# A change to a kernel

A Trainium2 kernel in Tile. Each change is traced through the code before it is run; then its result is given, and at the end why.

## The inputs

From the reference program:

~~~python
D_MODEL = 1024
BATCH = 1
SEQ = 1024
DEPTH = 2
N_EVEN = (DEPTH + 1) // 2
N_ODD = DEPTH // 2
A_WIDTH = D_MODEL // 2
A_EXPAND = 128
A_HEADS = A_WIDTH // A_EXPAND
A_DK = A_EXPAND
A_DV = A_WIDTH // A_HEADS
A_CHUNK = 64
B_WIDTH = D_MODEL - A_WIDTH
B_GROUPS = 4
B_GROUP_DIM = B_WIDTH // B_GROUPS
B_CHUNK = 128
C_HEADS = 16
C_HEAD_DIM = D_MODEL // C_HEADS
C_ROT_DIM = C_HEAD_DIM // 4
ROPE_THETA = 500000.0
C_BRANCHES = ((128, 1), (512, 4), (2048, 16))
C_BLOCK = 128
D_FF = 4 * D_MODEL
EPS = 1e-6
EVEN_IN = 4 * A_WIDTH + 2 * B_WIDTH
ODD_IN = 3 * D_MODEL
kernel_name = "hybrid_hgrn2_gmlp_dilated_attn"
F32 = jnp.float32
_drawn_inputs = setup_inputs
def setup_inputs(seed: int = 0) -> dict:
    key = jax.random.key(seed)
    ks = jax.random.split(key, 20)
    def nrm(k, shape, scale):
        return jax.random.normal(k, shape, F32) * scale
    def gain(k, shape):
        return 1.0 + 0.05 * jax.random.normal(k, shape, F32)
    return {
        'x': nrm(ks[0], (BATCH, SEQ, D_MODEL), 1.0),
        'positions': jnp.broadcast_to(jnp.arange(SEQ, dtype=jnp.int32), (BATCH, SEQ)),
        'norm_mix_pre': gain(ks[1], (DEPTH, D_MODEL)),
        'norm_mix_post': gain(ks[2], (DEPTH, D_MODEL)),
        'norm_ffn_pre': gain(ks[3], (DEPTH, D_MODEL)),
        'norm_ffn_post': gain(ks[4], (DEPTH, D_MODEL)),
        'w_in_even': nrm(ks[5], (N_EVEN, D_MODEL, EVEN_IN), D_MODEL ** -0.5),
        'lb_table': nrm(ks[6], (DEPTH + 1, A_WIDTH), 0.5),
        'a_norm': gain(ks[7], (N_EVEN, A_WIDTH)),
        'b_ln_g': gain(ks[8], (N_EVEN, B_WIDTH)),
        'b_ln_b': nrm(ks[9], (N_EVEN, B_WIDTH), 0.02),
        'b_ws': nrm(ks[10], (N_EVEN, B_GROUPS, B_CHUNK, B_CHUNK), B_CHUNK ** -0.5),
        'b_bias': 1.0 + nrm(ks[11], (N_EVEN, B_GROUPS, B_CHUNK), 0.1),
        'w_out_even': nrm(ks[12], (N_EVEN, A_WIDTH + B_WIDTH, D_MODEL), (A_WIDTH + B_WIDTH) ** -0.5),
        'w_in_odd': nrm(ks[13], (N_ODD, D_MODEL, ODD_IN), D_MODEL ** -0.5),
        'w_out_odd': nrm(ks[14], (N_ODD, D_MODEL, D_MODEL), D_MODEL ** -0.5),
        'w_ff1': nrm(ks[15], (DEPTH, D_MODEL, D_FF), D_MODEL ** -0.5),
        'w_ff2': nrm(ks[16], (DEPTH, D_FF, D_MODEL), D_FF ** -0.5),
    }
def setup_inputs(seed=0):
    import zlib
    import numpy as np
    out = dict(_drawn_inputs(seed))
    spreads = {}
    factors = {'lb_table': 3.307, 'a_norm': 2.676, 'b_ln_g': 3.73, 'b_ln_b': 8.0}
    for name, (base, spread) in spreads.items():
        noise = np.random.default_rng([zlib.crc32(name.encode()), seed]).standard_normal(out[name].shape)
        drawn = base * np.exp(spread * noise) if base else spread * noise
        out[name] = __import__('jax').numpy.asarray(drawn.astype(out[name].dtype))
    for name, factor in factors.items():
        out[name] = (out[name] * factor).astype(out[name].dtype)
    return out
~~~

## The kernel

This version passes the check below. Parts that the changes do not touch are left out, as marked.

~~~python
from contextlib import ExitStack
import concourse.bass as bass
import concourse.tile as tile
from concourse import mybir
F32 = mybir.dt.float32
F32R = mybir.dt.float32r
I32 = mybir.dt.int32
U8 = mybir.dt.uint8
AF = mybir.ActivationFunctionType
OP = mybir.AluOpType
PSUM = bass.MemoryType.PSUM
DRAM = bass.MemoryType.DRAM
P = 128
D = 1024
S = 1024
NT = S // P
NK = D // P
FF = 4096
EPS = 1e-6
WPN = 12288
ROPE_INV = [500000.0 ** (-j / 8.0) for j in range(8)]
LN2_8 = 8.0 * 0.6931471805599453
LN3_8 = 8.0 * 1.0986122886681098
GELU_C = 0.044715
GELU_S = 0.7978845608028654
NEG = -1.0e30
class Trunk:
    def __init__(self, ctx, tc, a, out):
        self.tc, self.nc, self.a, self.out = tc, tc.nc, a, out
        self.ctx = ctx
        nc = self.nc
        self.cp = ctx.enter_context(tc.tile_pool(name="const", bufs=1))
        self.rawp = ctx.enter_context(tc.tile_pool(name="raw", bufs=3))
        self.ps = ctx.enter_context(tc.tile_pool(name="ps", bufs=1, space=PSUM))
        self.dp = ctx.enter_context(tc.tile_pool(name="dram", bufs=1, space=DRAM))
        self.smp = ctx.enter_context(tc.tile_pool(name="small", bufs=6))
        self.HT = self.cp.tile([P, 2, NK, S], F32R, name="HT")
        self.WP = self.cp.tile([P, WPN], F32R, name="WP")
        self.wpos, self.wn, self.wlive = 0, 0, {}
        self.x1 = self.dp.tile([S, D], F32, name="x1")
        self.x2 = self.dp.tile([S, D], F32, name="x2")
        self.x3 = self.dp.tile([S, D], F32, name="x3")
        self.oTd = self.dp.tile([D, S], F32, name="oTd")
        self.late = []
    def after(self, n, fn):
        self.late.append([n, fn])
    def tick(self):
        run = []
        for e in self.late:
            e[0] -= 1
            if e[0] <= 0:
                run.append(e)
        for e in run:
            self.late.remove(e)
            e[1]()
    def flush(self):
        while self.late:
            self.tick()
    def mm_bank(self):
        return self.ps.tile([P, 512], F32, name="mm", tag="mm", bufs=3)
    def tr_bank(self, dt=F32):
        return self.ps.tile([P, 512], dt, name="tr", tag="tr", bufs=2)
    def a_bank(self):
        return self.ps.tile([P, 512], F32, name="pa", tag="pa", bufs=2)
    def b_bank(self):
        return self.ps.tile([P, 512], F32, name="pb", tag="pb", bufs=1)
    def small(self, n=1, dt=F32, nm="s"):
        return self.smp.tile([P, n], dt, name=f"{nm}{n}", tag=f"{nm}{n}")
    def walloc(self, n):
        al = 1536 if n % 1024 else 1024
        first = -(-self.wpos // al)
        for i in range(WPN // al):
            s = (first + i) * al % WPN
            e = s + n
            if not any(a < e and s < b for a, b in self.wlive.values()):
                break
        else:
            raise AssertionError("no room for weights")
        r = self.WP[:, s:e]
        self.wn += 1
        self.wlive[self.wn] = (s, e)
        self.wpos = e
        return r, self.wn
    def wfree(self, *ws):
        for w in ws:
            for key in w[1]:
                del self.wlive[key]
    def load_piece(self, hi, lo, srcs, n):
        nc = self.nc
        raw = self.rawp.tile([P, 512], F32, name="raw", tag="raw")[:, :n]
        m = n // len(srcs)
        for i, src in enumerate(srcs):
            nc.sync.dma_start(raw[:, i * m:(i + 1) * m], src)
        nc.scalar.activation(hi, raw, AF.Copy)
        nc.vector.tensor_tensor(lo, raw, hi.bitcast(F32), op=OP.subtract)
    def load_cols(self, w, segs, width, ks=range(0, NK, 2), buf=None):
        res = self.load_cols_lazy(w, segs, width, ks, buf)
        for _ in res[2]:
            pass
        return res
# ... lines 101 to 126 left out
    def load_rows(self, w, r0):
        res, keys = [], []
        for c in range(0, D, 512):
            b, key = self.walloc(1024)
            self.load_piece(b[:, :512], b[:, 512:], [w[r0:r0 + P, c:c + 512]], 512)
            res.append((b[:, :512], b[:, 512:]))
            keys.append(key)
        return res, keys
    def mm3(self, out, lh, ll, rh, rl, start, stop):
        nc = self.nc
        nc.tensor.matmul(out, lh, rh, start=start, stop=False)
        nc.tensor.matmul(out, lh, rl, start=False, stop=False)
        nc.tensor.matmul(out, ll, rh, start=False, stop=stop)
    def gemm_nat(self, t, w, c0, width, o=None):
        if o is None:
            o = self.mm_bank()[:, :width]
        ts = slice(t * P, (t + 1) * P)
        for k in range(NK):
            self.mm3(o, self.HT[:, 0, k, ts], self.HT[:, 1, k, ts],
                     w[0][k][0][:, c0:c0 + width], w[0][k][1][:, c0:c0 + width], k == 0, k == NK - 1)
        return o
    def gemm_tr(self, half, w, c0):
        bank = self.mm_bank()
        ts = slice(half * 512, half * 512 + 512)
        for k in range(NK):
            self.mm3(bank, w[0][k][0][:, c0:c0 + P], w[0][k][1][:, c0:c0 + P],
                     self.HT[:, 0, k, ts], self.HT[:, 1, k, ts], k == 0, k == NK - 1)
        return bank
    def rstd(self, ss, n, eps, dim):
        V = self.nc.vector
        t = self.small(n, nm="rt")
        V.tensor_scalar(t, ss, 1.0 / dim, eps, op0=OP.mult, op1=OP.add)
        i = self.small(n, I32, nm="ri")
        V.tensor_scalar(i, t.bitcast(I32), 1, None, op0=OP.logical_shift_right)
        y = self.small(n, I32, nm="rj")
        V.tensor_scalar(y, i, -1.0, float(0x5f3759df), op0=OP.mult, op1=OP.add)
        return self.newton(t, y.bitcast(F32), n, 3)
    def rstd_act(self, ss, n, eps, dim):
        t = self.small(n, nm="rt")
        self.nc.vector.tensor_scalar(t, ss, 1.0 / dim, eps, op0=OP.mult, op1=OP.add)
        y = self.small(n, nm="ry")
        self.nc.scalar.activation(y, t, AF.Abs_reciprocal_sqrt)
        return self.newton(t, y, n, 1)
    def newton(self, t, y, n, steps):
        V = self.nc.vector
        for _ in range(steps):
            z = self.small(n, nm="rz")
            if n == 1:
                V.tensor_scalar(z, t, y, y, op0=OP.mult, op1=OP.mult)
            else:
                V.tensor_tensor(z, y, y, op=OP.mult)
                V.tensor_tensor(z, z, t, op=OP.mult)
            V.tensor_scalar(z, z, -0.5, 1.5, op0=OP.mult, op1=OP.add)
            y2 = self.small(n, nm="rw")
            V.tensor_tensor(y2, y, z, op=OP.mult)
            y = y2
        return y
    def to_HT(self, t, parts):
        nc = self.nc
        ts = slice(t * P, (t + 1) * P)
        for b in range(2):
            tr = self.tr_bank()
            for j in range(4):
                nc.tensor.transpose(tr[:, j * P:(j + 1) * P], parts[4 * b + j], self.ident)
            tv = tr.rearrange("p (k t) -> p k t", k=4)
            hi = self.HT[:, 0, 4 * b:4 * b + 4, ts]
            nc.scalar.activation(hi, tv, AF.Copy)
            nc.vector.tensor_tensor(self.HT[:, 1, 4 * b:4 * b + 4, ts], tv, hi.bitcast(F32), op=OP.subtract)
    def prenorm(self, x, h, g):
        nc = self.nc
        ss = self.small(nm="ss")
        nc.scalar.activation(h, x, AF.Square, accum_out=ss)
        r = self.rstd_act(ss, 1, EPS, D)
        nc.vector.scalar_tensor_tensor(h, x, r, g, op0=OP.mult, op1=OP.mult)
    def h_to_HT(self, t, h):
        self.to_HT(t, [h[:, k * P:(k + 1) * P] for k in range(NK)])
    def row(self, pool, src, n, tag):
        r = pool.tile([P, n], F32, name=tag, tag=tag, bufs=1)
        self.nc.sync.dma_start(r, bass.AP(tensor=src.tensor, offset=src.offset, ap=[[0, P], [1, n]]))
        return r
    def consts(self):
        nc, cp = self.nc, self.cp
        self.ident = cp.tile([P, P], F32, name="ident")
        self.identr = cp.tile([P, P], F32R, name="identr")
        with ExitStack() as c:
            tp = c.enter_context(self.tc.tile_pool(name="tmpc", bufs=1, reuse_waits="tile"))
            d = tp.tile([P, P], I32, name="d")
            nc.gpsimd.iota(d, pattern=[[1, P]], base=0, channel_multiplier=-1)
            df = tp.tile([P, P], F32, name="df")
            nc.vector.tensor_copy(df, d)
            nc.vector.tensor_scalar(self.ident, df, 0.0, None, op0=OP.is_equal)
            nc.vector.tensor_scalar(self.identr, df, 0.0, None, op0=OP.is_equal)
    def rope_tables(self, tp):
        nc = self.nc
        pos = tp.tile([8, P], I32, name="pos")
        nc.sync.dma_start(pos, self.a["positions"].rearrange("o (t p) -> (o t) p", p=P))
        posf = tp.tile([8, P], F32, name="posf")
# ... lines 224 to 226 left out
        pc = tp.tile([P, 8], F32, name="pc")
        nc.vector.tensor_copy(pc, pt[:, :8])
        inv = tp.tile([P, 8], F32, name="inv")
        for j in range(8):
            nc.vector.memset(inv[:, j:j + 1], ROPE_INV[j])
        ang = tp.tile([P, 8, 8], F32, name="ang")
        nc.vector.tensor_tensor(ang, pc[:, :, None].to_broadcast([P, 8, 8]),
                                inv[:, None, :].to_broadcast([P, 8, 8]), op=OP.mult)
        n = tp.tile([P, 8, 8], F32, name="nrot")
# ... lines 236 to 242 left out
        ab = tp.tile([P, 8, 8], F32, name="ab")
# ... lines 244 to 246 left out
        self.cos2 = self.cp.tile([P, 8, 16], F32, name="cos2")
        self.sin2 = self.cp.tile([P, 8, 16], F32, name="sin2")
# ... lines 249 to 252 left out
    def consts0(self, pool):
        nc, a = self.nc, self.a
        with ExitStack() as c:
            tp = c.enter_context(self.tc.tile_pool(name="tmp0", bufs=1, reuse_waits="tile"))
            lt = tp.tile([12, P], F32, name="lt")
# ... lines 258 to 260 left out
            lb = tp.tile([P, 3, 4], F32, name="lb")
            nc.vector.tensor_copy(lb.rearrange("p d h -> p (d h)"), lp[:, :12])
            mx = tp.tile([P, 4], F32, name="lmx")
# ... lines 264 to 271 left out
            self.fc1 = pool.tile([P, 4], F32, name="fc1")
            self.fc0 = pool.tile([P, 4], F32, name="fc0")
            nc.vector.tensor_scalar(self.fc1, mx, -0.5, 0.5, op0=OP.mult, op1=OP.add)
            nc.vector.tensor_tensor(self.fc0, mx, self.fc1, op=OP.add)
            si = tp.tile([P, P], I32, name="si")
            ti = tp.tile([P, P], I32, name="ti")
            nc.gpsimd.iota(si, pattern=[[0, P]], base=0, channel_multiplier=1)
            nc.gpsimd.iota(ti, pattern=[[1, P]], base=0, channel_multiplier=0)
            xi = tp.tile([P, P], I32, name="xi")
            nc.vector.tensor_tensor(xi, si, ti, op=OP.bitwise_xor)
            xf = tp.tile([P, P], F32, name="xf")
            nc.vector.tensor_copy(xf, xi)
            gt = tp.tile([P, P], F32, name="gt")
            nc.vector.tensor_tensor(gt, ti, si, op=OP.is_gt)
            self.masks = pool.tile([P, 8, P], U8, name="masks")
            gs = []
            for l in range(7):
                g = tp.tile([P, P], F32, name=f"g{l}")
# ... lines 290 to 297 left out
            ge = tp.tile([P, P], F32, name="ge")
            nc.vector.tensor_tensor(ge, gt, self.ident, op=OP.add)
            nc.vector.tensor_scalar(ge, ge, 0.5, None, op0=OP.mult)
            self.wsT = pool.tile([P, 4, P], F32, name="wsT")
            ws = tp.tile([P, 4, P], F32, name="ws")
# ... lines 303 to 308 left out
            bs = tp.tile([4, P], F32, name="bs")
# ... lines 310 to 312 left out
            self.bsT = pool.tile([P, 4], F32, name="bsT")
# ... lines 314 to 318 left out
    def layer0_mix(self):
# ... lines 320 to 322 left out
        with ExitStack() as c:
            pl = c.enter_context(tc.tile_pool(name="l0", bufs=1, reuse_waits="tile"))
            oa = pl.tile([P, NT, 512], F32, name="oa")
            ob = pl.tile([P, NT, 512], F32, name="ob")
            plc = c.enter_context(tc.tile_pool(name="l0c", bufs=1, reuse_waits="tile"))
            with ExitStack() as c2:
                pn = c2.enter_context(tc.tile_pool(name="n0", bufs=2, reuse_waits="tile"))
                g = self.row(pn, a["norm_mix_pre"][0], D, "gpre")
                for t in range(NT):
                    x = pn.tile([P, D], F32, name="x")
                    nc.sync.dma_start(x, a["x"][0, t * P:(t + 1) * P, :])
                    h = pn.tile([P, D], F32, name="h")
# ... lines 335 to 339 left out
            with ExitStack() as c3:
                self.rope_tables(c3.enter_context(tc.tile_pool(name="tmpr", bufs=1, reuse_waits="tile")))
            pl2 = c.enter_context(tc.tile_pool(name="l0b", bufs=1, reuse_waits="tile"))
# ... lines 343 to 363 left out
            for n, (kind, c0) in enumerate(blocks):
# ... lines 365 to 371 left out
                for t in range(NT):
                    x = self.gemm_nat(t, cur, 0, 256)
                    if kind == "b":
                        if half == 0:
                            sums[t] = pl2.tile([P, 2], F32, name="bsum", tag="bsum", bufs=NT)
# ... lines 377 to 380 left out
                    elif kind == "u":
                        u = pl2.tile([P, 256], F32, name="u", tag="u", bufs=2)
                        self.gelu2(pl2, u, x)
                        nc.gpsimd.tensor_tensor(ob[:, t, cs], ob[:, t, cs], u, op=OP.mult)
                    else:
                        if half == 0:
                            self.onorm(pl2, oa[:, t])
                        th = pl2.tile([P, 256], F32, name="th", tag="th", bufs=2)
                        nc.scalar.activation(th, x, AF.Tanh, scale=0.5)
                        nc.vector.scalar_tensor_tensor(th, th, 1.0, x, op0=OP.add, op1=OP.mult)
                        nc.gpsimd.tensor_tensor(oa[:, t, cs], oa[:, t, cs], th, op=OP.mult)
                        if half == 1:
                            self.after(2, lambda t=t: self.to_HT(
                                t, [oa[:, t, k * P:(k + 1) * P] for k in range(4)] +
                                [ob[:, t, k * P:(k + 1) * P] for k in range(4)]))
# ... lines 396 to 398 left out
    def gelu2(self, pool, out, x, accum=None):
        nc = self.nc
        n = x.shape[-1]
        z = pool.tile([P, n], F32, name="gz", tag="gz", bufs=2)
        nc.scalar.activation(z, x, AF.Square)
        nc.vector.scalar_tensor_tensor(z, z, 1.0 / GELU_C, x, op0=OP.add, op1=OP.mult)
        nc.scalar.activation(z, z, AF.Tanh, scale=GELU_S * GELU_C)
        nc.vector.scalar_tensor_tensor(out, z, 1.0, x, op0=OP.add, op1=OP.mult, accum_out=accum)
    def gmlp_norm(self, pool, o, sums):
        nc = self.nc
        mu = self.small(nm="mu")
        nc.vector.tensor_tensor(mu, sums[:, 0:1], sums[:, 1:2], op=OP.add)
        nc.vector.tensor_scalar(mu, mu, -1.0 / 512, None, op0=OP.mult)
        vn = pool.tile([P, 512], F32, name="vn", tag="vn", bufs=3)
        ss = self.small(nm="ss")
        nc.scalar.activation(vn, o, AF.Square, bias=mu, accum_out=ss)
        r = self.rstd(ss, 1, 4.0 * EPS, 512)
        nc.vector.tensor_scalar(vn, o, mu, r, op0=OP.add, op1=OP.mult)
        nc.gpsimd.tensor_tensor(vn, vn, self.lng, op=OP.mult)
        nc.gpsimd.tensor_tensor(vn, vn, self.lnb, op=OP.add)
        return vn
    def gmlp_mix(self, o, vn):
        nc = self.nc
        tr = self.tr_bank()
        for g in range(4):
            nc.tensor.matmul(tr[:, g * P:(g + 1) * P], self.wsT[:, g], vn[:, g * P:(g + 1) * P],
                             start=True, stop=True)
        nc.vector.tensor_tensor(o.rearrange("p (g c) -> p g c", g=4), tr.rearrange("p (g c) -> p g c", g=4),
                                self.bsT[:, :, None].to_broadcast([P, 4, P]), op=OP.add)
    def onorm(self, pool, o):
        nc = self.nc
        ss = self.small(4, nm="ss")
        junk = pool.tile([P, 512], F32, name="vn", tag="vn", bufs=3)
        for h in range(4):
            nc.scalar.activation(junk[:, h * P:(h + 1) * P], o[:, h * P:(h + 1) * P], AF.Square,
                                 accum_out=ss[:, h:h + 1])
        r = self.rstd(ss, 4, EPS, P)
        ov = o.rearrange("p (h v) -> p h v", h=4)
        nc.vector.tensor_tensor(ov, ov, r[:, :, None].to_broadcast([P, 4, P]), op=OP.mult)
        nc.gpsimd.tensor_tensor(o, o, self.anr, op=OP.mult)
    def hgrn(self, pool, h, b, fps, qps, oa, state):
        nc = self.nc
        hs = slice(h * P, (h + 1) * P)
        F = pool.tile([P, 512], F32, name="hf", tag="hf", bufs=2)
        K = pool.tile([P, 512], F32, name="hk", tag="hk", bufs=2)
        Q = pool.tile([P, 512], F32, name="hq", tag="hq", bufs=2)
        A = pool.tile([P, 512], F32, name="hA", tag="hA", bufs=2)
        tot = pool.tile([P, 512], F32, name="htot", tag="htot", bufs=2)
        nc.gpsimd.memset(A, 0.0)
        nc.scalar.activation(F, fps, AF.Tanh, scale=0.5)
        nc.vector.tensor_scalar(F, F, self.fc1[:, h:h + 1], self.fc0[:, h:h + 1], op0=OP.mult, op1=OP.add)
        nc.vector.tensor_scalar(K, F, -1.0, 1.0, op0=OP.mult, op1=OP.add)
        nc.scalar.activation(Q, qps, AF.Tanh, scale=0.5)
        nc.vector.scalar_tensor_tensor(Q, Q, 1.0, qps, op0=OP.add, op1=OP.mult)
        def scores(level):
            pa = self.a_bank()
            for c in range(4):
                cs = slice(c * P, (c + 1) * P)
                nc.tensor.matmul(pa[:, cs], K[:, cs], Q[:, cs], start=True, stop=True)
            nc.vector.copy_predicated(A.rearrange("p (c t) -> p c t", c=4),
                                      self.masks[:, level][:, None, :].to_broadcast([P, 4, P]),
                                      pa.rearrange("p (c t) -> p c t", c=4))
# ... lines 461 to 476 left out
        tr = self.tr_bank()
# ... lines 478 to 480 left out
        Kn = pool.tile([P, 512], F32, name="hkn", tag="hkn", bufs=2)
        nc.scalar.activation(Kn, tr, AF.Copy)
        po = self.b_bank()
        for c in range(4):
# ... lines 485 to 489 left out
            if 4 * b + c < NT - 1:
                st = self.tr_bank()
                nc.tensor.matmul(st[:, :P], Kn[:, cs], v, start=True, stop=True)
                new = pool.tile([P, P], F32, name="hst", tag="hst", bufs=3)
# ... lines 494 to 500 left out
    def attn_mask(self, pool):
        G = self.nc.gpsimd
        self.maskd = self.dp.tile([P, S], F32, name="maskd")
        n = 256
        for c0 in range(0, S, n):
            x = pool.tile([P, D], F32, name="x", tag="x")
# ... lines 507 to 515 left out
            G.tensor_tensor(M, M, t, op=OP.add)
            G.tensor_scalar(M, M, -1.0, 0.0, op0=OP.add, op1=OP.max)
            self.nc.vector.tensor_scalar(e, d, 15, None, op0=OP.bitwise_and)
            G.tensor_scalar(t, e, 0, None, op0=OP.is_equal)
# ... lines 520 to 526 left out
            G.tensor_tensor(t, t, u, op=OP.add)
            G.dma_start(self.maskd[:, c0:c0 + n], t)
    def load_pair(self, w, p, ks=range(0, NK, 2)):
        return self.load_cols_lazy(w, [x * D + p * P for x in range(3)], P, ks)
    def layer1_mix(self):
        nc, a, tc = self.nc, self.a, self.tc
        with ExitStack() as c:
            pl = c.enter_context(tc.tile_pool(name="l1", bufs=2, reuse_waits="tile"))
            self.M = pl.tile([P, S], F32, name="amask", bufs=1)
            nc.sync.dma_start(self.M, self.maskd)
            self.QT, self.KT, self.VT = {}, {}, {}
            self.ready = -1
            gemm = self.qkv_stream(pl)
            busy = True
            for need in self.attn_stream(pl):
                while self.ready < need:
                    next(gemm)
                if busy:
                    busy = next(gemm, None) is not None
            assert not busy
    def qkv_stream(self, pl):
        w = self.a["w_in_odd"][0]
        wcur = self.wnext
        late = []
        for g in range(8 * NT):
            p, t = divmod(g, NT)
            if t == 0:
                self.KT[p] = pl.tile([P, 3, S], F32R, name="KT")
                self.VT[p] = pl.tile([P, NT, 2, P], F32R, name="VT")
                if p < 7:
                    wnext = self.load_pair(w, p + 1)
                else:
                    wnext = self.load_cols_lazy(self.a["w_out_odd"][0], [0], 256)
            o = self.mm_bank()[:, :384]
            ts = slice(t * P, (t + 1) * P)
            for k in range(NK):
                self.mm3(o, self.HT[:, 0, k, ts], self.HT[:, 1, k, ts], *wcur[0][k], k == 0, k == NK - 1)
                if k % 4 == 1:
                    next(wnext[2], None)
                if k == 4:
                    if late:
                        late.pop()()
                yield True
            late.append(self.qkv(pl, g, o))
            if t == NT - 1:
                self.wfree(wcur)
                wcur = wnext
        for _ in range(4):
            yield True
        late.pop()()
        self.wout = [wcur, self.load_cols(self.a["w_out_odd"][0], [256], 256)]
    def qkv(self, pl, g, o):
        nc = self.nc
        p, t = divmod(g, NT)
        VT, KT = self.VT[p], self.KT[p]
        nat = pl.tile([P, 4, 64], F32, name="nat")
        nc.scalar.activation(nat.rearrange("p a b -> p (a b)"), o[:, :256], AF.Copy)
        v = o[:, 256:384].rearrange("p (h d) -> p h d", h=2)
        nc.scalar.activation(VT[:, t, :, 0:64], v, AF.Copy)
        nc.vector.tensor_tensor(VT[:, t, :, 64:128], v, VT[:, t, :, 0:64].bitcast(F32), op=OP.subtract)
        ra = pl.tile([P, 4, 16], F32, name="ra")
        rb = pl.tile([P, 4, 16], F32, name="rb")
        G = nc.gpsimd
        G.tensor_tensor(ra, nat[:, :, 0:16], self.cos2[:, t][:, None, :].to_broadcast([P, 4, 16]), op=OP.mult)
        G.tensor_tensor(rb[:, :, 0:8], nat[:, :, 8:16], self.sin2[:, t, 0:8][:, None, :].to_broadcast([P, 4, 8]), op=OP.mult)
        G.tensor_tensor(rb[:, :, 8:16], nat[:, :, 0:8], self.sin2[:, t, 8:16][:, None, :].to_broadcast([P, 4, 8]), op=OP.mult)
        G.tensor_tensor(nat[:, :, 0:16], ra, rb, op=OP.add)
        SQ = pl.tile([P, 4, 64], F32R, name="SQ")
        SK = pl.tile([P, 2, 2, 64], F32R, name="SK")
        SL = pl.tile([P, 2, 64], F32R, name="SL")
        qn, kn = nat[:, 0:2], nat[:, 2:4]
        nc.scalar.activation(SQ[:, 0::3], qn, AF.Copy)
        nc.vector.tensor_tensor(SQ[:, 1:3], qn, SQ[:, 0::3].bitcast(F32), op=OP.subtract)
        nc.scalar.activation(SK[:, :, 0], kn, AF.Copy)
        nc.scalar.activation(SK[:, :, 1], kn, AF.Copy)
        nc.vector.tensor_tensor(SL, kn, SK[:, :, 0].bitcast(F32), op=OP.subtract)
        def turn():
            QT = pl.tile([P, 2, P], F32R, name="QT", bufs=4)
            tr = self.tr_bank(F32R)
            for x in range(2):
                nc.tensor.transpose(tr[:, x * P:(x + 1) * P], SQ[:, 2 * x:2 * x + 2].rearrange("p a b -> p (a b)"), self.identr)
            nc.scalar.activation(QT.rearrange("p a b -> p (a b)"), tr[:, :256], AF.Copy)
            tr = self.tr_bank(F32R)
            for x in range(2):
                nc.tensor.transpose(tr[:, x * P:(x + 1) * P], SK[:, x].rearrange("p a b -> p (a b)"), self.identr)
            nc.tensor.transpose(tr[:, 2 * P:3 * P], SL.rearrange("p a b -> p (a b)"), self.identr)
            nc.scalar.activation(KT[:, :, t * P:(t + 1) * P], tr[:, :384].rearrange("p (a b) -> p a b", a=3), AF.Copy)
            self.QT[g] = QT
            self.ready = g
        return turn
    def attn_stream(self, pl):
        units = [(p, m, x) for p in range(8) for m in range(4) for x in range(2)]
        prev = None
        for u in units + [None]:
            if u:
                p, m, x = u
                if x == 0:
                    oT = pl.tile([P, 256], F32, name="oT")
                ps = []
                for i in (2 * m, 2 * m + 1):
                    yield from self.scores(pl, p, i, x, ps)
            if prev:
                yield from self.values(pl, *prev)
            if u:
                prev = (p, m, x, ps, oT)
    def scores(self, pl, p, i, x, ps):
        nc = self.nc
        n = P * (i + 1)
        m0 = P * (NT - 1 - i)
        g = p * NT + i
        yield g
        Pt = pl.tile([P, S], F32, name="P", bufs=4)
        mx = self.small(2, nm="mx")
        half = slice(64 * x, 64 * x + 64)
        for c0 in range(0, n, 512):
            c1 = min(n, c0 + 512)
            if c0:
                yield g
            pa = self.a_bank()
            nc.tensor.matmul(pa[:, :c1 - c0], self.QT[g][:, x], self.KT[p][:, x, c0:c1], start=True, stop=False)
            nc.tensor.matmul(pa[:, :c1 - c0], self.QT[g][half, x], self.KT[p][half, 2, c0:c1], start=False, stop=True)
            nc.vector.tensor_tensor_reduce(out=Pt[:, c0:c1], in0=pa[:, :c1 - c0], in1=self.M[:, m0 + c0:m0 + c1],
                                           op0=OP.add, op1=OP.max, scale=1.0, scalar=-3.0e38,
                                           accum_out=mx[:, c0 // 512:c0 // 512 + 1])
        nm = self.small(nm="nm")
        if n > 512:
            nc.vector.tensor_tensor(nm, mx[:, 0:1], mx[:, 1:2], op=OP.max)
            nc.vector.tensor_scalar(nm, nm, -0.125, None, op0=OP.mult)
        else:
            nc.vector.tensor_scalar(nm, mx[:, 0:1], -0.125, None, op0=OP.mult)
        den = self.small(nm="den")
        nc.scalar.activation(Pt[:, :n], Pt[:, :n], AF.Exp, bias=nm, scale=0.125, accum_out=den)
        rd = self.small(nm="rd")
        nc.vector.reciprocal(rd, den)
        nc.vector.tensor_scalar(Pt[:, :n], Pt[:, :n], rd, None, op0=OP.mult)
        ps.append(Pt)
    def values(self, pl, p, m, x, Ps, oT):
        nc = self.nc
        VT = self.VT[p]
        po = self.b_bank()
        last = 2 * m + 1
        g = p * NT + last
        todo = None
        def product(PT, cols):
            for jj, c0, c1 in cols:
                out = po[:, 256 - (c1 - c0):256]
                for hl in range(2):
                    nc.tensor.matmul(out, VT[:, jj, x], PT[:, hl, c0:c1], start=(jj == 0 and hl == 0),
                                     stop=(jj == last and hl == 1), skip_group_check=True)
        for j in range(0, last + 1, 2):
            yield g
            tr = self.tr_bank()
            cols = []
            w = 0
            for jj in (j, j + 1):
                first = w
                for y, i in enumerate((2 * m, 2 * m + 1)):
                    if jj <= i:
                        nc.tensor.transpose(tr[:, w:w + P], Ps[y][:, jj * P:(jj + 1) * P], self.ident)
                        w += P
                cols.append((jj, first, w))
            PT = pl.tile([P, 2, 512], F32R, name="PT")
            nc.scalar.activation(PT[:, 0, :w], tr[:, :w], AF.Copy)
            nc.vector.tensor_tensor(PT[:, 1, :w], tr[:, :w], PT[:, 0, :w].bitcast(F32), op=OP.subtract)
            if todo:
                yield g
                product(*todo)
            todo = (PT, cols)
        yield g
        product(*todo)
        mine, other = slice(64 * x, 64 * x + 64), slice(64 - 64 * x, 128 - 64 * x)
        tmp = pl.tile([P, 256], F32, name="otmp")
        nc.scalar.activation(tmp[mine], po[other, :256], AF.Copy)
        nc.vector.tensor_tensor(oT[mine], po[mine, :256], tmp[mine], op=OP.add)
        if x:
            nc.gpsimd.dma_start(self.oTd[p * P:(p + 1) * P, m * 256:(m + 1) * 256], oT)
    def reload_oT(self, pool, t):
        nc = self.nc
        ts = slice(t * P, (t + 1) * P)
        raw = pool.tile([P, NK, P], F32, name="x", tag="x")
        nc.sync.dma_start(raw, self.oTd.rearrange("(k p) t -> p k t", p=P)[:, :, ts])
        hi = self.HT[:, 0, :, ts]
        nc.scalar.activation(hi, raw, AF.Copy)
        nc.vector.tensor_tensor(self.HT[:, 1, :, ts], raw, hi.bitcast(F32), op=OP.subtract)
    def out_and_ffn(self, l, wo, xin, xmid, xout):
        nc, a, tc = self.nc, self.a, self.tc
        w1, w2 = a["w_ff1"][l], a["w_ff2"][l]
        with ExitStack() as c:
            pl = c.enter_context(tc.tile_pool(name=f"f{l}", bufs=2, reuse_waits="tile"))
            gpost = self.row(pl, a["norm_mix_post"][l], D, "gpost")
            gpre = self.row(pl, a["norm_ffn_pre"][l], D, "gpre")
            ys = [pl.tile([P, D], F32, name=f"y{t}", tag=f"y{t}", bufs=1) for t in range(NT)]
            if l == 1:
                for t in range(NT):
                    self.reload_oT(pl, t)
            wide = pl.tile([P, 4 * NK * 256], F32R, name="wide", tag="hid", bufs=1)
# ... lines 723 to 736 left out
            hid = pl.tile([P, 8 * S], F32R, name="hid", tag="hid", bufs=1).rearrange("p (h j t) -> p h j t", h=2, j=4)
# ... lines 738 to 741 left out
            for g in range(ng):
# ... lines 743 to 765 left out
                for t in range(NT):
# ... lines 767 to 777 left out
                    if g == ng - 1:
                        self.tick()
                        x = self.postnorm(pl, t, ys[t], gpost, xmid, xout)
                        if l == 0:
                            self.prenorm(x, ys[t], gpre)
                            self.after(3, lambda t=t: self.h_to_HT(t, ys[t]))
                self.wfree(*r2)
            if l == 0:
# ... lines 786 to 789 left out
    def ff1(self, pl, hid, j, hf, w, c0):
        nc = self.nc
        bank = self.gemm_tr(hf, w, c0)
        ts = slice(hf * 512, hf * 512 + 512)
        r = pl.tile([P, 512], F32, name="relu")
        nc.scalar.activation(r, bank, AF.Relu)
        nc.scalar.activation(hid[:, 0, j, ts], r, AF.Square)
        nc.vector.tensor_tensor(r, r, r, op=OP.mult)
        nc.vector.tensor_tensor(hid[:, 1, j, ts], r, hid[:, 0, j, ts].bitcast(F32), op=OP.subtract)
    def postnorm(self, pl, t, y, g, xin, xout):
        nc = self.nc
        rows = slice(t * P, (t + 1) * P)
        x = pl.tile([P, D], F32, name="x", tag="x")
        nc.sync.dma_start(x, xin[rows, :])
        ss = self.small(2, nm="ps")
        junk = pl.tile([P, 512], F32, name="relu")
        for hf in range(2):
            nc.scalar.activation(junk, y[:, hf * 512:hf * 512 + 512], AF.Square, accum_out=ss[:, hf:hf + 1])
        s1 = self.small(nm="s1")
        nc.vector.tensor_tensor(s1, ss[:, 0:1], ss[:, 1:2], op=OP.add)
        r = self.rstd_act(s1, 1, EPS, D)
        nc.vector.scalar_tensor_tensor(y, y, r, g, op0=OP.mult, op1=OP.mult)
        nc.gpsimd.tensor_tensor(x, x, y, op=OP.add)
        nc.gpsimd.dma_start(xout[rows, :], x)
        return x
    def build(self):
        a = self.a
        self.consts()
        self.layer0_mix()
        self.out_and_ffn(0, a["w_out_even"][0], a["x"][0], self.x1, self.x2)
        self.layer1_mix()
        self.out_and_ffn(1, a["w_out_odd"][0], self.x2, self.x3, self.out[0])
_INS = ["x", "positions", "norm_mix_pre", "norm_mix_post", "norm_ffn_pre", "norm_ffn_post", "w_in_even", "lb_table",
        "a_norm", "b_ln_g", "b_ln_b", "b_ws", "b_bias", "w_out_even", "w_in_odd", "w_out_odd", "w_ff1", "w_ff2"]
_OUTS = [((1, 1024, 1024), "float32")]
def trunk_kernel(tc, args, out):
    with ExitStack() as ctx:
        Trunk(ctx, tc, args, out).build()
def kernel(**inputs):
    import numpy as _np
# ... lines 830 to 835 left out
    for name in _INS:
        v = _np.ascontiguousarray(inputs[name])
        arrays[f"in_{name}_dram"] = v
        args[name] = nc.dram_tensor(f"in_{name}_dram", v.shape, _mybir.dt.from_np(v.dtype), kind="ExternalInput").ap()
    outs = []
    for i, (shape, dtype) in enumerate(_OUTS):
        dt = _mybir.dt.from_np(_np.dtype(dtype))
        outs.append(nc.dram_tensor(f"out_{i}_dram", shape, dt, kind="ExternalOutput").ap())
# ... lines 844 to 848 left out
~~~

## The check

Each version is built for the chip and then run in the instruction-level simulator with its race detector on. The run must end, and the outputs must be finite and agree with the reference within bounds. A version can fail by a data race, a semaphore race, a deadlock, NaN or inf, wrong values, a read of memory that it has not written, or a refusal by the build. The simulator fills memory that was never written with NaN and refuses most reads of bytes that still belong to an earlier tile. Tile gives a tile its slot at its first write; tiles of one tag take their slots in the order in which the code first writes them, while other ready work may be reordered; a deadlock over slots is found when the kernel is built. The race detector takes semaphore waits and drains, with what follows from them, as order. Queue order serves between TensorE's matmuls and transposes, except in the row-tile case below; on another engine it does not order a compute instruction's write after an earlier compute instruction's read, whatever the distance. It also counts as data races, when nothing orders them, two engines on one PSUM bank and 32-partition quadrant, reads included; two matmuls from different row tiles of one tiling mode into one bank and quadrant; and two Pool instructions in which different Q7 cores both read or both write the same 16 partitions, the cores being counted from each operand's start partition. A wait on an engine's compute instruction covers its earlier compute instructions. Most reads of SBUF or PSUM bytes last written under another tensor's name are refused, padding included.

## Change 1, to the kernel above

~~~diff
--- before.py
+++ after.py
@@ -18,6 +18,7 @@
 FF = 4096
 EPS = 1e-6
 WPN = 12288
+SMALL = 384
 ROPE_INV = [500000.0 ** (-j / 8.0) for j in range(8)]
 LN2_8 = 8.0 * 0.6931471805599453
 LN3_8 = 8.0 * 1.0986122886681098
@@ -33,9 +34,10 @@
         self.rawp = ctx.enter_context(tc.tile_pool(name="raw", bufs=3))
         self.ps = ctx.enter_context(tc.tile_pool(name="ps", bufs=1, space=PSUM))
         self.dp = ctx.enter_context(tc.tile_pool(name="dram", bufs=1, space=DRAM))
-        self.smp = ctx.enter_context(tc.tile_pool(name="small", bufs=6))
         self.HT = self.cp.tile([P, 2, NK, S], F32R, name="HT")
         self.WP = self.cp.tile([P, WPN], F32R, name="WP")
+        self.smalls = self.cp.tile([P, SMALL], F32, name="smalls")
+        self.spos = 0
         self.wpos, self.wn, self.wlive = 0, 0, {}
         self.x1 = self.dp.tile([S, D], F32, name="x1")
         self.x2 = self.dp.tile([S, D], F32, name="x2")
@@ -64,8 +66,12 @@
         return self.ps.tile([P, 512], F32, name="pa", tag="pa", bufs=2)
     def b_bank(self):
         return self.ps.tile([P, 512], F32, name="pb", tag="pb", bufs=1)
-    def small(self, n=1, dt=F32, nm="s"):
-        return self.smp.tile([P, n], dt, name=f"{nm}{n}", tag=f"{nm}{n}")
+    def small(self, n=1, dt=F32):
+        if self.spos + n > SMALL:
+            self.spos = 0
+        r = self.smalls[:, self.spos:self.spos + n]
+        self.spos += n
+        return r if dt == F32 else r.bitcast(dt)
     def walloc(self, n):
         al = 1536 if n % 1024 else 1024
         first = -(-self.wpos // al)
@@ -154,30 +160,30 @@
         return bank
     def rstd(self, ss, n, eps, dim):
         V = self.nc.vector
-        t = self.small(n, nm="rt")
+        t = self.small(n)
         V.tensor_scalar(t, ss, 1.0 / dim, eps, op0=OP.mult, op1=OP.add)
-        i = self.small(n, I32, nm="ri")
+        i = self.small(n, I32)
         V.tensor_scalar(i, t.bitcast(I32), 1, None, op0=OP.logical_shift_right)
-        y = self.small(n, I32, nm="rj")
+        y = self.small(n, I32)
         V.tensor_scalar(y, i, -1.0, float(0x5f3759df), op0=OP.mult, op1=OP.add)
         return self.newton(t, y.bitcast(F32), n, 3)
     def rstd_act(self, ss, n, eps, dim):
-        t = self.small(n, nm="rt")
+        t = self.small(n)
         self.nc.vector.tensor_scalar(t, ss, 1.0 / dim, eps, op0=OP.mult, op1=OP.add)
-        y = self.small(n, nm="ry")
+        y = self.small(n)
         self.nc.scalar.activation(y, t, AF.Abs_reciprocal_sqrt)
         return self.newton(t, y, n, 1)
     def newton(self, t, y, n, steps):
         V = self.nc.vector
         for _ in range(steps):
-            z = self.small(n, nm="rz")
+            z = self.small(n)
             if n == 1:
                 V.tensor_scalar(z, t, y, y, op0=OP.mult, op1=OP.mult)
             else:
                 V.tensor_tensor(z, y, y, op=OP.mult)
                 V.tensor_tensor(z, z, t, op=OP.mult)
             V.tensor_scalar(z, z, -0.5, 1.5, op0=OP.mult, op1=OP.add)
-            y2 = self.small(n, nm="rw")
+            y2 = self.small(n)
             V.tensor_tensor(y2, y, z, op=OP.mult)
             y = y2
         return y
@@ -194,7 +200,7 @@
             nc.vector.tensor_tensor(self.HT[:, 1, 4 * b:4 * b + 4, ts], tv, hi.bitcast(F32), op=OP.subtract)
     def prenorm(self, x, h, g):
         nc = self.nc
-        ss = self.small(nm="ss")
+        ss = self.small()
         nc.scalar.activation(h, x, AF.Square, accum_out=ss)
         r = self.rstd_act(ss, 1, EPS, D)
         nc.vector.scalar_tensor_tensor(h, x, r, g, op0=OP.mult, op1=OP.mult)
@@ -406,11 +412,11 @@
         nc.vector.scalar_tensor_tensor(out, z, 1.0, x, op0=OP.add, op1=OP.mult, accum_out=accum)
     def gmlp_norm(self, pool, o, sums):
         nc = self.nc
-        mu = self.small(nm="mu")
+        mu = self.small()
         nc.vector.tensor_tensor(mu, sums[:, 0:1], sums[:, 1:2], op=OP.add)
         nc.vector.tensor_scalar(mu, mu, -1.0 / 512, None, op0=OP.mult)
         vn = pool.tile([P, 512], F32, name="vn", tag="vn", bufs=3)
-        ss = self.small(nm="ss")
+        ss = self.small()
         nc.scalar.activation(vn, o, AF.Square, bias=mu, accum_out=ss)
         r = self.rstd(ss, 1, 4.0 * EPS, 512)
         nc.vector.tensor_scalar(vn, o, mu, r, op0=OP.add, op1=OP.mult)
@@ -427,7 +433,7 @@
                                 self.bsT[:, :, None].to_broadcast([P, 4, P]), op=OP.add)
     def onorm(self, pool, o):
         nc = self.nc
-        ss = self.small(4, nm="ss")
+        ss = self.small(4)
         junk = pool.tile([P, 512], F32, name="vn", tag="vn", bufs=3)
         for h in range(4):
             nc.scalar.activation(junk[:, h * P:(h + 1) * P], o[:, h * P:(h + 1) * P], AF.Square,
@@ -535,15 +541,45 @@
             self.M = pl.tile([P, S], F32, name="amask", bufs=1)
             nc.sync.dma_start(self.M, self.maskd)
             self.QT, self.KT, self.VT = {}, {}, {}
-            self.ready = -1
-            gemm = self.qkv_stream(pl)
-            busy = True
-            for need in self.attn_stream(pl):
-                while self.ready < need:
-                    next(gemm)
-                if busy:
-                    busy = next(gemm, None) is not None
-            assert not busy
+            self.ready = self.qdone = self.held = -1
+            c.enter_context(tc.manual_schedule())
+            self.gemm = self.qkv_stream(pl)
+            units = [(p, m, x) for p in range(8) for m in range(4) for x in range(2)]
+            Ps, oT = [], None
+            for f in self.scores(pl, *units[0], Ps):
+                f()
+            for n, (p, m, x) in enumerate(units):
+                if x == 0:
+                    oT = pl.tile([P, 256], F32, name="oT")
+                T, V = self.values(pl, p, m, x, Ps, oT)
+                Ps = []
+                Sc = self.scores(pl, *units[n + 1], Ps) if n + 1 < len(units) else []
+                h = (len(Sc) + 1) // 2
+                T[0]()
+                self.chunk()
+                for y in range(m + 1):
+                    if y < m:
+                        T[y + 1]()
+                        self.chunk()
+                    if m == 0:
+                        self.steps(Sc)
+                    self.chunk()
+                    V[y]()
+                    if m and y < 2:
+                        self.steps(Sc[:h] if y == 0 else Sc[h:])
+                self.chunk()
+                self.chunk()
+            while self.chunk():
+                pass
+    def chunk(self):
+        if self.held - 6 > self.qdone:
+            return False
+        return next(self.gemm, False)
+    def steps(self, fs):
+        for i, f in enumerate(fs):
+            f()
+            if i % 2:
+                self.chunk()
     def qkv_stream(self, pl):
         w = self.a["w_in_odd"][0]
         wcur = self.wnext
@@ -566,6 +602,7 @@
                 if k == 4:
                     if late:
                         late.pop()()
+                self.held = g - 1 if k == 3 else -1
                 yield True
             late.append(self.qkv(pl, g, o))
             if t == NT - 1:
@@ -573,6 +610,7 @@
                 wcur = wnext
         for _ in range(4):
             yield True
+        self.held = -1
         late.pop()()
         self.wout = [wcur, self.load_cols(self.a["w_out_odd"][0], [256], 256)]
     def qkv(self, pl, g, o):
@@ -601,7 +639,7 @@
         nc.scalar.activation(SK[:, :, 1], kn, AF.Copy)
         nc.vector.tensor_tensor(SL, kn, SK[:, :, 0].bitcast(F32), op=OP.subtract)
         def turn():
-            QT = pl.tile([P, 2, P], F32R, name="QT", bufs=4)
+            QT = pl.tile([P, 2, P], F32R, name="QT", bufs=6)
             tr = self.tr_bank(F32R)
             for x in range(2):
                 nc.tensor.transpose(tr[:, x * P:(x + 1) * P], SQ[:, 2 * x:2 * x + 2].rearrange("p a b -> p (a b)"), self.identr)
@@ -614,67 +652,50 @@
             self.QT[g] = QT
             self.ready = g
         return turn
-    def attn_stream(self, pl):
-        units = [(p, m, x) for p in range(8) for m in range(4) for x in range(2)]
-        prev = None
-        for u in units + [None]:
-            if u:
-                p, m, x = u
-                if x == 0:
-                    oT = pl.tile([P, 256], F32, name="oT")
-                ps = []
-                for i in (2 * m, 2 * m + 1):
-                    yield from self.scores(pl, p, i, x, ps)
-            if prev:
-                yield from self.values(pl, *prev)
-            if u:
-                prev = (p, m, x, ps, oT)
-    def scores(self, pl, p, i, x, ps):
-        nc = self.nc
-        n = P * (i + 1)
-        m0 = P * (NT - 1 - i)
-        g = p * NT + i
-        yield g
-        Pt = pl.tile([P, S], F32, name="P", bufs=4)
-        mx = self.small(2, nm="mx")
+    def scores(self, pl, p, m, x, Ps):
+        nc = self.nc
         half = slice(64 * x, 64 * x + 64)
-        for c0 in range(0, n, 512):
+        state = {}
+        def step(i, c0):
+            n = P * (i + 1)
+            m0 = P * (NT - 1 - i)
+            g = p * NT + i
+            while self.ready < g:
+                self.chunk()
+            if c0 == 0:
+                state["P"] = pl.tile([P, S], F32, name="P", bufs=4)
+                state["mx"] = self.small(2)
+            Pt, mx = state["P"], state["mx"]
             c1 = min(n, c0 + 512)
-            if c0:
-                yield g
             pa = self.a_bank()
             nc.tensor.matmul(pa[:, :c1 - c0], self.QT[g][:, x], self.KT[p][:, x, c0:c1], start=True, stop=False)
             nc.tensor.matmul(pa[:, :c1 - c0], self.QT[g][half, x], self.KT[p][half, 2, c0:c1], start=False, stop=True)
             nc.vector.tensor_tensor_reduce(out=Pt[:, c0:c1], in0=pa[:, :c1 - c0], in1=self.M[:, m0 + c0:m0 + c1],
                                            op0=OP.add, op1=OP.max, scale=1.0, scalar=-3.0e38,
                                            accum_out=mx[:, c0 // 512:c0 // 512 + 1])
-        nm = self.small(nm="nm")
-        if n > 512:
-            nc.vector.tensor_tensor(nm, mx[:, 0:1], mx[:, 1:2], op=OP.max)
-            nc.vector.tensor_scalar(nm, nm, -0.125, None, op0=OP.mult)
-        else:
-            nc.vector.tensor_scalar(nm, mx[:, 0:1], -0.125, None, op0=OP.mult)
-        den = self.small(nm="den")
-        nc.scalar.activation(Pt[:, :n], Pt[:, :n], AF.Exp, bias=nm, scale=0.125, accum_out=den)
-        rd = self.small(nm="rd")
-        nc.vector.reciprocal(rd, den)
-        nc.vector.tensor_scalar(Pt[:, :n], Pt[:, :n], rd, None, op0=OP.mult)
-        ps.append(Pt)
+            if c1 < n:
+                return
+            if x:
+                self.qdone = g
+            nm = self.small()
+            if n > 512:
+                nc.vector.tensor_tensor(nm, mx[:, 0:1], mx[:, 1:2], op=OP.max)
+                nc.vector.tensor_scalar(nm, nm, -0.125, None, op0=OP.mult)
+            else:
+                nc.vector.tensor_scalar(nm, mx[:, 0:1], -0.125, None, op0=OP.mult)
+            den = self.small()
+            nc.scalar.activation(Pt[:, :n], Pt[:, :n], AF.Exp, bias=nm, scale=0.125, accum_out=den)
+            rd = self.small()
+            nc.vector.reciprocal(rd, den)
+            nc.vector.tensor_scalar(Pt[:, :n], Pt[:, :n], rd, None, op0=OP.mult)
+            Ps.append(Pt)
+        return [lambda i=i, c0=c0: step(i, c0) for i in (2 * m, 2 * m + 1) for c0 in range(0, P * (i + 1), 512)]
     def values(self, pl, p, m, x, Ps, oT):
         nc = self.nc
         VT = self.VT[p]
-        po = self.b_bank()
         last = 2 * m + 1
-        g = p * NT + last
-        todo = None
-        def product(PT, cols):
-            for jj, c0, c1 in cols:
-                out = po[:, 256 - (c1 - c0):256]
-                for hl in range(2):
-                    nc.tensor.matmul(out, VT[:, jj, x], PT[:, hl, c0:c1], start=(jj == 0 and hl == 0),
-                                     stop=(jj == last and hl == 1), skip_group_check=True)
-        for j in range(0, last + 1, 2):
-            yield g
+        state = {}
+        def turn(j):
             tr = self.tr_bank()
             cols = []
             w = 0
@@ -688,18 +709,27 @@
             PT = pl.tile([P, 2, 512], F32R, name="PT")
             nc.scalar.activation(PT[:, 0, :w], tr[:, :w], AF.Copy)
             nc.vector.tensor_tensor(PT[:, 1, :w], tr[:, :w], PT[:, 0, :w].bitcast(F32), op=OP.subtract)
-            if todo:
-                yield g
-                product(*todo)
-            todo = (PT, cols)
-        yield g
-        product(*todo)
-        mine, other = slice(64 * x, 64 * x + 64), slice(64 - 64 * x, 128 - 64 * x)
-        tmp = pl.tile([P, 256], F32, name="otmp")
-        nc.scalar.activation(tmp[mine], po[other, :256], AF.Copy)
-        nc.vector.tensor_tensor(oT[mine], po[mine, :256], tmp[mine], op=OP.add)
-        if x:
-            nc.gpsimd.dma_start(self.oTd[p * P:(p + 1) * P, m * 256:(m + 1) * 256], oT)
+            state[j] = PT, cols
+        def product(j):
+            if j == 0:
+                state["po"] = self.b_bank()
+            po = state["po"]
+            PT, cols = state[j]
+            for jj, c0, c1 in cols:
+                out = po[:, 256 - (c1 - c0):256]
+                for hl in range(2):
+                    nc.tensor.matmul(out, VT[:, jj, x], PT[:, hl, c0:c1], start=(jj == 0 and hl == 0),
+                                     stop=(jj == last and hl == 1), skip_group_check=True)
+            if j + 1 < last:
+                return
+            mine, other = slice(64 * x, 64 * x + 64), slice(64 - 64 * x, 128 - 64 * x)
+            tmp = pl.tile([P, 256], F32, name="otmp")
+            nc.scalar.activation(tmp[mine], po[other, :256], AF.Copy)
+            nc.vector.tensor_tensor(oT[mine], po[mine, :256], tmp[mine], op=OP.add)
+            if x:
+                nc.gpsimd.dma_start(self.oTd[p * P:(p + 1) * P, m * 256:(m + 1) * 256], oT)
+        js = range(0, last + 1, 2)
+        return [lambda j=j: turn(j) for j in js], [lambda j=j: product(j) for j in js]
     def reload_oT(self, pool, t):
         nc = self.nc
         ts = slice(t * P, (t + 1) * P)
@@ -801,11 +831,11 @@
         rows = slice(t * P, (t + 1) * P)
         x = pl.tile([P, D], F32, name="x", tag="x")
         nc.sync.dma_start(x, xin[rows, :])
-        ss = self.small(2, nm="ps")
+        ss = self.small(2)
         junk = pl.tile([P, 512], F32, name="relu")
         for hf in range(2):
             nc.scalar.activation(junk, y[:, hf * 512:hf * 512 + 512], AF.Square, accum_out=ss[:, hf:hf + 1])
-        s1 = self.small(nm="s1")
+        s1 = self.small()
         nc.vector.tensor_tensor(s1, ss[:, 0:1], ss[:, 1:2], op=OP.add)
         r = self.rstd_act(s1, 1, EPS, D)
         nc.vector.scalar_tensor_tensor(y, y, r, g, op0=OP.mult, op1=OP.mult)
~~~

### Trace

1. The hunks, in order.
- `SMALL = 384`; the pool `smp` goes, and one const tile `smalls` [128, 384] F32 with cursor `spos` replaces it.
- `small()` returns a column slice of `smalls`, wrapping at 384. `rstd`, `rstd_act`, `newton`, `prenorm`, `gmlp_norm`, `onorm` and `postnorm` drop `nm=`.
- `layer1_mix` enters `tc.manual_schedule()` and interleaves `scores`, `values` and the QKV stream by hand, with counters `ready`, `qdone`, `held`; `chunk` and `steps` are new.
- `qkv_stream` sets `held`; tag QT goes from 4 to 6 slots.
- `scores` and `values` become lists of closures over tags P(4), PT(2), otmp(2), oT(2) and banks pa(2), tr(2), pb(1).

2. Does space hold in layer 1?
- Global: HT 65536, WP 49152, raw 6144, ident and identr 1024, cos2 and sin2 1024, smalls 1536. Sum 124416 bytes per partition.
- Pool l1: M 4096, KT 24576, VT 16384, nat 2048, ra and rb 1024, SQ 2048, SK 2048, SL 1024, QT 6144, oT 2048, P 16384, PT 8192, otmp 2048. Sum 88064.
- replaced It fits with a few hundred bytes over.
- The old pool had 20 tags of 6 slots padded to 32 bytes, 3840 bytes. So smalls plus two more QT slots (3584) is slightly less than before.

3. Can a ring slice be overwritten while its value is still needed? The longest chain is `rstd` for n = 4: ss, t, i, y, then three times z and y2, 40 columns. The result is consumed at once by `onorm`. In layer 1, `mx` waits across one more score step, and the `chunk` calls between take no small. A lap is 384 columns, so no live value is passed. In the rest of the printed code, `prenorm` and `postnorm` likewise use r on the next line.

4. Is a reuse one lap later ordered? The slices belong to one tile, so access history supplies write-after-read edges between engines, for example ACT reading `nm` as bias and DVE writing that column later. For a DVE read followed by a DVE write a lap later, queue order alone would not serve. The DVE chains between contain read-after-write waits on later DVE instructions (`reciprocal` then `tensor_scalar` with `rd`), and a wait on a later one covers the earlier read. Each slice is written before it is read: `ss` by accum_out, `mx` columns by the reduce, the rest by the preceding line. The bitcasts stay within the same tensor and are 4-byte, so start alignment holds.

5. Under manual order a slot is safe when its previous readers come earlier in the code. QT first. `turn` of g' = g-1 runs at k == 4 of g, and the preceding yield at k == 3 sets `self.held = g - 1`. `chunk` refuses while held - 6 > qdone. Turn g' reuses the slot of g'-6, whose last reader is the x = 1 score that sets `qdone`. First trips: g' = 0 to 5 need no old slot. Middle: g' = 14 needs qdone ≥ 8, that is unit (1,0,1). These match.

6. The last turn, g' = 63, runs after four yields with `held` = -1, so no guard covers it. Is 57 finished by then? The guard on 62 needs qdone ≥ 56. `qdone` becomes 56 and 57 in two steps of unit (7,0,1), one call each. `steps` calls `chunk` only after odd i, and the second step's `ready` is already met by the x = 0 unit. No chunk fits between, so 57 is done first.

7. Can `while self.ready < g: self.chunk()` spin for ever? When unit (p,m,0) asks for g = 8p+2m+1, qdone is at least 8p+2m-1 = g-2. While ready < g, held is at most g, and g-6 ≤ g-2. The chunk is never refused. For m = 0, p = 0: qdone = -1, held ≤ 1. Closed. At the end qdone = 63, so `while self.chunk()` stops only when the generator is exhausted, after `self.wout` is set.

8. KT and VT, two slots each. VT[p] is first written by `qkv` of g = 8p, after that g's k == 3 gate, which needs qdone ≥ 8p-7 = 8(p-1)+1. That value is set while values of (p-1,0,0) run, so all values of p-2 are already issued. KT[p] comes later still, and its old readers, the scores of p-2, are earlier yet. `values` reads VT up to `last`; `qkv(g)` precedes `turn(g)`, which sets `ready`, and the scores waited for that.

9. P, four slots. In iteration n, unit n holds two and the scores of n+1 write two. Unit n-1's P tiles were last read by its T closures, all called in iteration n-1. All of Sc runs: at m = 0 whole, otherwise Sc[:h] at y = 0 and Sc[h:] at y = 1, which exists as m ≥ 1. So both Ps entries exist before T[0].

10. PT, two slots: T[0], T[1], V[0], T[2], V[1]; T[y+1] reuses the slot of PT y-1, already read by V[y-1]. For m = 3 the last trip is y = 3 with V[3] only. Banks: each tr is read by ACT and then by DVE, whose input includes the ACT result, so those reads are ordered. po is born in product(0) and read in the product where j + 1 == last; the next po comes in the next iteration, so one pb slot suffices. ACT reads po before DVE, which needs `tmp`. oT alternates over two slots and its DMA follows both halves.

11. Other per-g tiles: nat, SQ, SK and SL of g are read by `turn(g)` at k == 4 of g+1, before `qkv(g+1)`; two slots serve. mm banks are read by `qkv` before another lap of three. Closure arguments are bound by defaults, and `Ps = []` rebinds without touching the list already passed.

12. In `scores` the two matmuls keep their flags and order: full rows, then a 64-row half into one bank. The next user of that pa slot waits for the DVE reduce. The interleaved transposes and products target other banks, so no start flag clears an open group. In po, jj = 0 still covers all 256 columns with the only start.

13. Left-out lines (load_cols_lazy, layer0_mix, out_and_ffn, hgrn and others) could call `small` with `nm=`; they cannot be judged. The behaviour of `manual_schedule` itself is only known by name.

14. No fault was met. The riskiest new access is the write of QT by `turn`, closed by `if self.held - 6 > self.qdone` and, for g = 63, by the pairing of 56 and 57 in step 6. The space total is close but inside. The forecast is that the version passes.

Verdict before the run: it passes the check (chance of passing: 83 in 100).

### Result

The version passed the check.

## Why change 1 passed

A near version deadlocked:

~~~text
DeadlockException: Deadlock detected!
Tile raw_17994 (needed by I-17995, InstDMACopy from kernel.py::93) is waiting for a slot of tag 'raw' (without tag= or offset=, a tile's tag is its name) of pool 'raw' (bufs=3); all of that tag's slots are held by raw_17982, raw_17986, raw_17990.
Tile QT_17627 (needed by I-17631, InstActivation from kernel.py::636) is waiting for a slot of tag 'QT' (without tag= or offset=, a tile's tag is its name) of pool 'l1' (bufs=4); all of that tag's slots are held by QT_17169, QT_17294, QT_17403, QT_17504.
[cut]
~~~

From that version to this one (the hunks that bear on the fault; 12 others are left out):

~~~diff
--- before.py
+++ after.py
@@ -536,5 +542,5 @@
             nc.sync.dma_start(self.M, self.maskd)
             self.QT, self.KT, self.VT = {}, {}, {}
-            self.ready = -1
+            self.ready = self.qdone = self.held = -1
             c.enter_context(tc.manual_schedule())
             self.gemm = self.qkv_stream(pl)
@@ -567,4 +573,6 @@
                 pass
     def chunk(self):
+        if self.held - 6 > self.qdone:
+            return False
         return next(self.gemm, False)
     def steps(self, fs):
@@ -595,4 +603,5 @@
                     if late:
                         late.pop()()
+                self.held = g - 1 if k == 3 else -1
                 yield True
             late.append(self.qkv(pl, g, o))
@@ -602,4 +611,5 @@
         for _ in range(4):
             yield True
+        self.held = -1
         late.pop()()
         self.wout = [wcur, self.load_cols(self.a["w_out_odd"][0], [256], 256)]
@@ -630,5 +640,5 @@
         nc.vector.tensor_tensor(SL, kn, SK[:, :, 0].bitcast(F32), op=OP.subtract)
         def turn():
-            QT = pl.tile([P, 2, P], F32R, name="QT", bufs=4)
+            QT = pl.tile([P, 2, P], F32R, name="QT", bufs=6)
             tr = self.tr_bank(F32R)
             for x in range(2):
@@ -666,5 +676,7 @@
             if c1 < n:
                 return
-            nm = self.small(nm="nm")
+            if x:
+                self.qdone = g
+            nm = self.small()
             if n > 512:
                 nc.vector.tensor_tensor(nm, mx[:, 0:1], mx[:, 1:2], op=OP.max)
~~~

QT could most easily have broken. `turn` writes a fresh QT, and the readers of the old one are score matmuls that the same Python loop issues separately, and without a guard may issue later. Under the fixed order of `tc.manual_schedule()`, a write that needs a slot can never start if a reader that must free the slot stands behind it on its engine or depends on work that does; the message fits this rule.

The near version's `chunk` was a bare `next(self.gemm, False)` with `bufs=4`. Its message has QT_17627, needed by an InstActivation, waiting while four older QT tiles hold every slot: the stream had run a fifth `turn` ahead of the scores. The raw line is likely a consequence, ACT work that frees raw standing behind the stuck copy; the message does not name that link.

Here `bufs=6` pairs with `if self.held - 6 > self.qdone`. `held` is set to `g - 1` just before the resume that runs `turn(g - 1)`, and `qdone` moves only when `x` is 1, after the tile's last score matmul. So `turn(14)` waits for `qdone` 8. The last `turn(63)` runs with `held` at -1; 57 is already scored, because no `chunk` falls between the steps that set 56 and 57.

Whether the guard or the two extra slots alone would do is not run.

On a chip. No chip run of this version is shown, and a pass in the simulator leaves that open.

The trace in hindsight. The forecast was right. Steps 5 to 7 decided it: guard distance equal to slot count, the unguarded last turn, and no endless refusal (g-6 never exceeds g-2).

Step 10 is false in "each tr is read by ACT and then by DVE": the two tr banks in the `turn` of `qkv` are read by ACT alone; the sentence holds for the `turn` of `values`. Step 11 is false in "nat, SQ, SK and SL of g are read by `turn(g)`": `turn` reads SQ, SK and SL; nat is read only inside `qkv`. Neither changes the result.

The space total recounts to 212480 against about 208 KiB, and the build accepts it. Step 13 rested on left-out lines and on `manual_schedule`, known by name; the pass settles both for the simulator.

To carry over. When a hand-ordered Tile schedule lets a producer stream run ahead, check that every resume which first-writes a tile is held back until the last reader of the tile one slot count earlier has been issued, and check the unguarded last trip separately.
